# A change to a kernel

A Trainium2 kernel in Tile. Each change is traced through the code before it is run; then its result is given, and at the end why.

## The inputs

From the reference program:

~~~python
D_MODEL = 1024
BATCH = 1
SEQ = 256
DEPTH = 2
GRID_W = 64
CTX_LEN = 256
NA_HEADS = 8
NA_HEAD_DIM = 64
NA_KH = 8
NA_KW = 16
NA_W = NA_HEADS * NA_HEAD_DIM
MLA_HEADS = 8
MLA_NOPE = 64
MLA_ROPE = 32
MLA_V = 64
MLA_Q_LORA = 256
MLA_KV_LORA = 128
MLA_OUT_W = MLA_HEADS * MLA_V
ROPE_THETA = 10000.0
Q_BLOCK = 128
MIX_W = NA_W + MLA_OUT_W
IN_COLS = 3 * NA_W + MLA_Q_LORA + MLA_KV_LORA + MLA_ROPE
SPLITS = [NA_W, 2 * NA_W, 3 * NA_W, 3 * NA_W + MLA_Q_LORA, 3 * NA_W + MLA_Q_LORA + MLA_KV_LORA]
POOL_WINDOWS = (2, 4, 8, 16)
POOL_GROUPS = len(POOL_WINDOWS)
POOL_GROUP = D_MODEL // POOL_GROUPS
FFN_DIM = 2816
N_EXPERTS = 8
TOP_K = 2
EXPERT_DIM = 3584
N_ATTN_LAYERS = (DEPTH + 1) // 2
N_POOL_LAYERS = DEPTH // 2
DEEPNORM_ALPHA = (2 * DEPTH) ** 0.25
DEEPNORM_BETA = (8 * DEPTH) ** -0.25
LN_EPS = 1e-5
RMS_EPS = 1e-6
kernel_name = 'hybrid_na_mla_pool_moe_trunk'
_drawn_inputs = setup_inputs
def setup_inputs(seed: int = 0) -> dict:
    key = jax.random.key(seed)
    ks = iter(jax.random.split(key, 40))
    def nrm(shape, scale):
        return jax.random.normal(next(ks), shape, jnp.float32) * scale
    D = D_MODEL
    beta = DEEPNORM_BETA
    return {
        'x': nrm((BATCH, SEQ, D), 1.0),
        'c': nrm((BATCH, D), 1.0),
        'ctx': nrm((BATCH, CTX_LEN, D), 1.0),
        'c_ctx': nrm((D,), 1.0),
        'mod_w': nrm((DEPTH, D, 6 * D), D ** -0.5),
        'mod_b': nrm((DEPTH, 6 * D), 0.02),
        'ln1_g': 1.0 + nrm((DEPTH, D), 0.02),
        'ln1_b': nrm((DEPTH, D), 0.02),
        'ln2_g': 1.0 + nrm((DEPTH, D), 0.02),
        'ln2_b': nrm((DEPTH, D), 0.02),
        'attn_w_in': nrm((N_ATTN_LAYERS, D, IN_COLS), D ** -0.5),
        'na_rel_bias': nrm((N_ATTN_LAYERS, NA_HEADS, 2 * NA_KH - 1, 2 * NA_KW - 1), 0.5),
        'mla_q_norm': 1.0 + nrm((N_ATTN_LAYERS, MLA_Q_LORA), 0.02),
        'mla_w_q_up': nrm((N_ATTN_LAYERS, MLA_Q_LORA, MLA_HEADS * (MLA_NOPE + MLA_ROPE)), MLA_Q_LORA ** -0.5),
        'mla_kv_norm': 1.0 + nrm((N_ATTN_LAYERS, MLA_KV_LORA), 0.02),
        'mla_w_kv_up': nrm((N_ATTN_LAYERS, MLA_KV_LORA, MLA_HEADS * (MLA_NOPE + MLA_V)), MLA_KV_LORA ** -0.5),
        'attn_w_out': nrm((N_ATTN_LAYERS, MIX_W, D), MIX_W ** -0.5 * beta),
        'ffn_w_gate': nrm((N_ATTN_LAYERS, D, FFN_DIM), D ** -0.5),
        'ffn_w_up': nrm((N_ATTN_LAYERS, D, FFN_DIM), D ** -0.5),
        'ffn_w_down': nrm((N_ATTN_LAYERS, FFN_DIM, D), FFN_DIM ** -0.5 * beta),
        'pool_w': nrm((N_POOL_LAYERS, POOL_GROUPS, POOL_GROUP, POOL_GROUP), POOL_GROUP ** -0.5 * beta),
        'pool_scale': 1.0 + nrm((N_POOL_LAYERS, D), 0.02),
        'moe_router': nrm((N_POOL_LAYERS, D, N_EXPERTS), D ** -0.5),
        'moe_w_gate': nrm((N_POOL_LAYERS, N_EXPERTS, D, EXPERT_DIM), D ** -0.5),
        'moe_w_up': nrm((N_POOL_LAYERS, N_EXPERTS, D, EXPERT_DIM), D ** -0.5),
        'moe_w_down': nrm((N_POOL_LAYERS, N_EXPERTS, EXPERT_DIM, D), EXPERT_DIM ** -0.5 * beta),
    }
def setup_inputs(seed=0):
    import zlib
    import numpy as np
    out = dict(_drawn_inputs(seed))
    spreads = {}
    factors = {'na_rel_bias': 4.786, 'mla_q_norm': 8.0, 'mla_kv_norm': 8.0, 'pool_scale': 23.898}
    for name, (base, spread) in spreads.items():
        noise = np.random.default_rng([zlib.crc32(name.encode()), seed]).standard_normal(out[name].shape)
        drawn = base * np.exp(spread * noise) if base else spread * noise
        out[name] = __import__('jax').numpy.asarray(drawn.astype(out[name].dtype))
    for name, factor in factors.items():
        out[name] = (out[name] * factor).astype(out[name].dtype)
    return out
~~~

## The kernel

This version passes the check below. Parts that the changes do not touch are left out, as marked.

~~~python
from contextlib import ExitStack
import numpy as np
import concourse.bass as bass
import concourse.tile as tile
from concourse import mybir
F32 = mybir.dt.float32
F32R = mybir.dt.float32r
I32 = mybir.dt.int32
AF = mybir.ActivationFunctionType
OP = mybir.AluOpType
AX = mybir.AxisListType
PSUM = bass.MemoryType.PSUM
SP = mybir.EngineType.SP
PE = mybir.EngineType.PE
P = 128
D = 1024
KB = D // P
S = 256
# ... lines 19 to 78 left out
        self.tiles, self.m = tiles, m
# ... lines 80 to 83 left out
class Trunk:
    def __init__(self, tc, I, out, dbg=None):
        self.tc, self.nc, self.I, self.out, self.dbg = tc, tc.nc, I, out, dbg or {}
# ... lines 87 to 90 left out
        return self.psp.tile([P, 512], F32, name=name, bufs=1 if name == "o" else 3)
    def acc(self):
        return self.psa.tile([P, 512], F32, name="acc")
# ... lines 94 to 97 left out
        return pool.tile([P, 2048], F32, name="wt")
# ... lines 99 to 106 left out
    def rsqrt(self, v, n):
# ... lines 108 to 112 left out
        V.tensor_scalar(y.bitcast(I32), i, -1.0, float(0x5f3759df), op0=OP.mult, op1=OP.add)
        for _ in range(3):
            V.tensor_mul(t, y, y)
            V.scalar_tensor_tensor(t, t, -0.5, v, op0=OP.mult, op1=OP.mult)
            V.scalar_tensor_tensor(y, t, 1.5, y, op0=OP.add, op1=OP.mult)
        return y
    def split(self, hi, lo, src, eng=None):
        nc = self.nc
        nc.scalar.copy(hi, src)
        return (eng or nc.vector).tensor_sub(lo, src, hi.bitcast(F32))
    def mm3(self, out, lh, ll, rh, rl, start, stop):
        nc = self.nc
        nc.tensor.matmul(out, lh, rh, start=start, stop=False, skip_group_check=True)
        nc.tensor.matmul(out, lh, rl, start=False, stop=False, skip_group_check=True)
        return nc.tensor.matmul(out, ll, rh, start=False, stop=stop, skip_group_check=True)
    def transposes(self, dst, srcs, copy, pool=None):
        nc = self.nc
        t = (pool or self.ps)()
        for j, s in enumerate(srcs):
            nc.tensor.transpose(t[0:s.shape[1], j * P:(j + 1) * P], s, self.ident)
        copy(dst, t)
    def new_stats(self):
        return self.sm.tile([P, NT, 2], F32, name="bmv")
    def rstd(self, mv):
# ... lines 137 to 141 left out
        V.scalar_tensor_tensor(nb, mv[:, :, 0], -1.0, r, op0=OP.mult, op1=OP.mult)
# ... lines 143 to 150 left out
    def build(self):
        tc, nc, I = self.tc, self.nc, self.I
        with ExitStack() as st:
# ... lines 154 to 167 left out
            self.ident = cst[:, C_ID:C_ID + P]
# ... lines 169 to 176 left out
    def columns(self, dst, vecs):
        n = dst.shape[1]
        row = self.const.tile([n, P], F32, name=f"row{n}")
        at = 0
# ... lines 181 to 185 left out
        self.nc.tensor.transpose(t[:, 0:n], row, self.ident[0:n, 0:n])
        self.nc.vector.tensor_copy(dst, t[:, 0:n])
    def vectors(self):
        nc, I = self.nc, self.I
# ... lines 190 to 199 left out
        nc, I = self.nc, self.I
# ... lines 201 to 211 left out
    def mod_tile(self, w):
# ... lines 213 to 215 left out
        raw = self.mp.tile([P, 512], F32, name="raw")
        nc.scalar.copy(raw, t)
        return raw
    def mod_sums(self, t, w):
        for k in range(8):
            q = k % 4
            self.nc.tensor.matmul(t[q * 32:q * 32 + 32], self.cS[:, k], w[k], start=(k < 4), stop=(k >= 4),
                                  skip_group_check=True)
    def mod_cols(self, raw, dst, bias):
        nc = self.nc
        t = self.ps()
        for j in range(4):
            nc.tensor.matmul(t[:, 2 * j:2 * j + 2], raw[:, j * P:(j + 1) * P], self.cst[:, C_SELT:C_SELT + 2],
                             start=(j == 0), stop=True, skip_group_check=True)
        nc.vector.tensor_add(dst, t[:, 0:8].rearrange("p (j v) -> p j v", v=2), bias[:, :, None].to_broadcast([P, 4, 2]))
    def mod_issue(self, layer, n, finish, pool=None, on_pe=False):
        nc, I = self.nc, self.I
# ... lines 233 to 236 left out
        acc = None if on_pe else self.mp.tile([P, 512], F32, name="raw")
        job = self.mod_parts(w, mb, acc, finish)
# ... lines 239 to 242 left out
    def mod_parts(self, w, mb, acc, finish):
        nc = self.nc
        if acc is None:
            t = self.ps()
            self.mod_sums(t, w)
            acc = self.mp.tile([P, 512], F32, name="raw")
            nc.vector.tensor_add(acc, t, mb)
            yield
            finish(acc, None, self.four)
            return
        for k in range(8):
            nc.vector.scalar_tensor_tensor(acc, w[k], self.ccol[:, k:k + 1], mb if k == 0 else acc, op0=OP.mult, op1=OP.add)
            if k % 2:
                yield
        finish(acc, self.mod_bank, self.ones)
# ... lines 258 to 266 left out
    def sum_rows(self, dst):
        def finish(acc, bank, rows):
            nc = self.nc
            t = self.ps(bank)
            nc.tensor.matmul(t, rows, acc, start=True, stop=True)
            nc.scalar.copy(dst, t)
        return finish
    def sum_cols(self, dst):
        def finish(acc, bank, rows):
            nc = self.nc
            t = self.ps(bank)
            for j in range(4):
                nc.tensor.matmul(t[:, j:j + 1], acc[:, j * P:(j + 1) * P], rows[:, 0:1], start=(j == 0), stop=True,
                                 skip_group_check=True)
            nc.vector.tensor_copy(dst, t[:, 0:4])
        return finish
    def layer0_attention(self):
        tc, nc, I = self.tc, self.nc, self.I
# ... lines 285 to 287 left out
        with ExitStack() as st:
# ... lines 289 to 307 left out
            def turn_x(x, c0, k2s, copy):
                for k2 in k2s:
                    self.transposes(xT[:, 2 * k2:2 * k2 + 2, c0:c0 + S], [x[:, tt, (2 * k2 + u) * P:(2 * k2 + u + 1) * P] for u in range(2) for tt in range(2)],
                                    lambda d, t: copy(d, t.rearrange("p (u q) -> p u q", u=2)))
            turn_x(xl, 0, range(4), nc.scalar.copy)
# ... lines 313 to 321 left out
            def modulated(half):
                for k in range(half * 4, half * 4 + 4):
                    h = tmp.tile([P, 512], F32, name="sc", bufs=4)
                    nc.vector.tensor_scalar(h[:, 0:S], xT[:, k, 0:S], mcol[:, 1, k, 0:1], mcol[:, 0, k, 0:1], op0=OP.mult, op1=OP.add)
# ... lines 326 to 351 left out
            outs = [(tt, self.acc(), 0 if tt < 2 else 256) for tt in range(4)]
# ... lines 353 to 362 left out
            for tt, t, c0 in outs:
                nc.scalar.copy(lat[:, tt, c0:416], t[:, c0:416])
# ... lines 365 to 368 left out
            junk = tmp.tile([P, S], F32, name="sc", bufs=4)
# ... lines 370 to 373 left out
            nc.vector.tensor_scalar(ss[:, 0:2], ss[:, 0:2], 1.0 / 256, RMS_EPS, op0=OP.mult, op1=OP.add)
            nc.vector.tensor_scalar(ss[:, 2:6], ss[:, 2:6], 1.0 / 128, RMS_EPS, op0=OP.mult, op1=OP.add)
            rs = self.rsqrt(ss, 6)
            for tt in range(4):
                if tt < 2:
                    nc.vector.tensor_scalar(lat[:, tt, 0:256], lat[:, tt, 0:256], rs[:, tt:tt + 1], None, op0=OP.mult)
                nc.vector.tensor_scalar(lat[:, tt, 256:384], lat[:, tt, 256:384], rs[:, 2 + tt:3 + tt], None, op0=OP.mult)
# ... lines 381 to 404 left out
            qcT = ap.tile([P, 2, S], F32, name="qcT")
            kvT = ap.tile([P, 512], F32, name="kvT")
            KT = ap.tile([96, 8, 512], F32, name="t16")
            QT = ap.tile([96, 8, S], F32, name="o8")
            def latents():
                for b in range(2):
                    self.transposes(qcT[:, b], [lat[:, tt, b * P:(b + 1) * P] for tt in range(2)],
                                    lambda d, t: nc.vector.tensor_scalar(d, t[:, 0:S], self.vcol[:, 48 + b:49 + b], None, op0=OP.mult))
                self.transposes(kvT, [lat[:, tt, 256:384] for tt in range(4)],
                                lambda d, t: nc.vector.tensor_scalar(d, t, self.vcol[:, 50:51], None, op0=OP.mult))
            def latent_keys():
                krT = tmp.tile([32, 512], F32, name="sc", bufs=4)
                self.transposes(krT, [lat[:, tt, 384:416] for tt in range(4)], lambda d, t: nc.vector.tensor_copy(d, t[0:32]))
                for h in range(8):
                    nc.gpsimd.tensor_copy(KT[64:96, h], krT)
                for h2 in range(4):
                    t = self.ps()
                    for u in range(2):
                        nc.tensor.matmul(t[u * 64:u * 64 + 64], wkv[:, 2 * h2 + u, 0:64], kvT, start=True, stop=True,
                                         skip_group_check=True)
                    for u in range(2):
                        nc.scalar.copy(KT[0:64, 2 * h2 + u], t[u * 64:u * 64 + 64])
            qn2 = ap.tile([P, 2048], F32, name="va")
            def latent_queries(tt):
                qn = qn2[:, tt * 1024:tt * 1024 + 768].rearrange("p (h f) -> p h f", f=96)
                for g in range(2):
                    t = self.ps()
                    for b in range(2):
                        nc.tensor.matmul(t[:, 0:384], qcT[:, b, tt * P:(tt + 1) * P], wq[:, b, g * 384:(g + 1) * 384],
                                         start=(b == 0), stop=(b == 1))
                    nc.scalar.copy(qn[:, g * 4:g * 4 + 4], t[:, 0:384].rearrange("p (h f) -> p h f", f=96))
                rope(qn[:, :, 64:96], tt, 8)
                return qn
            def turn_queries(qn, tt):
                for g in range(2):
                    self.transposes(QT[:, g * 4:g * 4 + 4, tt * P:(tt + 1) * P], [qn[:, g * 4 + j] for j in range(4)],
                                    lambda d, t: nc.scalar.copy(d, t[0:96].rearrange("p (h q) -> p h q", h=4)))
            qaT = ap.tile([P, 4, S], F32, name="qaT")
            kaT = ap.tile([P, 4, 512], F32, name="kaT")
            for j in range(4):
                t = self.ps()
                transposed(w, j, t, S)
                nc.vector.tensor_scalar(qaT[:, j], t[:, 0:S], 0.125, None, op0=OP.mult)
                if j == 0:
                    next_mod()
                if j == 2:
                    latents()
            w = wn
            wv = self.stream_rows(w_in[:, :, 1024:1536])
            next_mod()
            qns = []
            for j in range(4):
                t = self.ps()
                transposed(w, j, t, 512)
                nc.scalar.copy(kaT[:, j], t)
                if j < 2:
                    qns.append(latent_queries(j))
                if j == 1:
                    latent_keys()
                    next_mod()
                if j > 1:
                    turn_queries(qns[j - 2], j - 2)
            rb = I["na_rel_bias"]
            brev = [self.stream_slot()[:, 0:1536] for _ in range(2)]
            for rr in range(2):
                for h in range(8):
                    nc.sync.dma_start(brev[h // 4][rr * 64:rr * 64 + 64, (h % 4) * 384:(h % 4 + 1) * 384].rearrange("p (a b) -> p a b", a=6),
                                      bass.AP(tensor=rb.tensor, offset=rb.offset + h * 465 + (5 - rr) * 31 - 48,
                                              ap=[[1, 64], [31, 6], [1, 64]]))
            next_mod()
            va = ap.tile([P, 4, 512], F32, name="va")
            bias = ap.tile([P, 3200], F32, name="lw")[:, 0:3072].rearrange("p (h a b) -> p h a b", h=8, a=6)
            mask = self.cst[:, C_MASK:C_MASK + 64]
            bflat = bias.rearrange("p h a b -> p (h a) b")
            def bias_block(j):
                t = self.ps()
                nc.tensor.matmul(t, self.cst[:, C_REV:C_REV + P], brev[j // 3][:, (j % 3) * 512:(j % 3 + 1) * 512], start=True, stop=True)
                nc.vector.tensor_add(bflat[:, j * 8:j * 8 + 8], t.rearrange("p (a b) -> p a b", a=8),
                                     mask[:, None, :].to_broadcast([P, 8, 64]))
            self.rotate_o = False
            w_out = I["attn_w_out"][0].rearrange("(k p) f -> p k f", p=P)
# ... lines 486 to 491 stand in the diff
                    blk, u, qt = units[i + n]
                    h = (blk % 4) * 2 + u
                    qs = slice(qt * P, (qt + 1) * P)
                    if blk < 4:
                        nc.tensor.matmul(s_ps[n], qaT[u * 64:u * 64 + 64, blk, qs], kaT[u * 64:u * 64 + 64, blk], start=True, stop=False,
                                         skip_group_check=True)
                    else:
                        nc.tensor.matmul(s_ps[n], QT[:, h, qs], KT[:, h], start=True, stop=True)
                for n in range(2):
                    blk, u, qt = units[i + n]
                    if blk < 4:
                        nc.tensor.matmul(s_ps[n][:, 0:S], self.ident,
                                         bias[:, (blk % 4) * 2 + u, 2 - 2 * qt:6 - 2 * qt].rearrange("p a b -> p (a b)"),
                                         start=False, stop=True, skip_group_check=True)
                for n in range(2):
                    softmax(i + n, s_ps[n])
            def softmax(i, s_ps):
                blk, u, qt = units[i]
                h = (blk % 4) * 2 + u
                nmax = self.sm.tile([P, 1], F32, name="nmax", bufs=4)
                sc = tmp.tile([P, 512], F32, name="sc", bufs=4)
                scale = 1.0
                nc.vector.reduce_max(nmax, s_ps, axis=AX.X, negate=True)
                if blk >= 4:
                    scale = MLA_SCALE
                    nc.vector.tensor_scalar(nmax, nmax, scale, None, op0=OP.mult)
# ... lines 518 to 531 stand in the diff
                for kt in range(4):
                    for u in range(2):
                        h = (blk % 4) * 2 + u
                        nc.tensor.matmul(o_ps[u * 64:u * 64 + 64, 0:S], v[:, kt, h * 64:h * 64 + 64], PTs[blk, u][:, kt],
                                         start=(kt == 0), stop=(kt == 3), skip_group_check=True)
                self.split(oH[:, blk], oL[:, blk], o_ps[:, 0:S])
            def out_stream(half):
                hs = slice(half * 512, (half + 1) * 512)
                for b in (4, 0):
                    w = self.stream(w_out[:, b:b + 4, hs])
                    nc.gpsimd.tensor_mul(w, w, g1[:, None, hs].to_broadcast([P, 4, 512]))
                    ws[half, b] = w
            def out_split(half, blk, hl, eng=None):
                self.split(hl[:, 0], hl[:, 1], ws[half, blk // 4 * 4][:, blk % 4], eng)
                wp[half, blk] = hl
            def project(half, n):
                blk = blocks[n]
                w = wp[half, blk]
                for tt in range(2):
                    self.mm3(y_ps[tt][half], oH[:, blk, tt * P:(tt + 1) * P], oL[:, blk, tt * P:(tt + 1) * P], w[:, 0], w[:, 1],
                             n == 0, n == KB - 1)
            outs = [(tt, self.acc(), 0) for tt in range(4)]
            def meanwhile(k2):
                if k2 in (1, 2):
                    scores(2 * k2 - 2)
                if k2 > 1:
                    next_mod()
            natural(wv, 512, outs, meanwhile)
            for tt, t, _ in outs:
                nc.scalar.copy(va[:, tt], t)
            vm = e8k(0)
            oH = e8k(1, F32R).rearrange("p a (b q) -> p (a b) q", q=S)
            oL = e8k(2, F32R).rearrange("p a (b q) -> p (a b) q", q=S)
            for tt in range(4):
                t = self.acc()
                nc.tensor.matmul(t, kvT[:, tt * P:(tt + 1) * P], wkv[:, :, 64:128], start=True, stop=True)
                nc.scalar.copy(vm[:, tt], t)
            y_ps = [[self.acc()] for tt in range(2)]
            out_stream(0)
            later, w0 = [], e8k(3, F32R)
            for i, (blk, u, qt) in enumerate(units):
                if i in (8, 16, 26):
                    self.mod_finish(int(i < 26), "o")
                    if mods:
                        self.mod_issue(*mods.pop(0))
                if i in (2, 4, 6, 8, 10, 12):
                    bias_block(i // 2 - 1)
                if i % 2 == 0 and i + 4 < len(units):
                    scores(i + 4)
                turn(i)
                if i % 4 == 0 and i:
                    values(units[i - 1][0])
                if i % 4 == 2:
                    if i > 4:
                        project(0, i // 4 - 1)
                    out_split(0, blk, w0[:, 2 * (i // 4 % 2):2 * (i // 4 % 2) + 2])
                if i == 16:
                    out_stream(1)
                if i == 19:
                    places = [ap.tile([P, 8, 512], F32R, name="t16"), ap.tile([P, 4, 512], F32R, name="o8"), e8k(0, F32R)]
                    later = [t[:, 2 * j:2 * j + 2] for t in places for j in range(t.shape[1] // 2)]
                if i > 20 and later:
                    out_split(1, blocks[8 - len(later)], later.pop(0), nc.gpsimd)
            self.ffn_first = self.ffn_load(0)
            self.ffn_parts = []
            for w in self.ffn_first[:2]:
                t = self.stream_slot().bitcast(F32R).rearrange("p (i k f) -> p i k f", i=2, k=KB)
                self.split(t[:, 0], t[:, 1], w[:, :, 0:P])
                self.ffn_parts.append((t[:, 0], t[:, 1]))
            self.pe_order = ExitStack()
            self.pe_order.enter_context(tc.manual_schedule(engines={PE}))
            values(blocks[-1])
            project(0, KB - 1)
            for tt in range(2):
                y_ps[tt].append(self.acc())
            for n in range(KB):
                project(1, n)
            t = self.ps("o")
            for i in range(4):
                nc.tensor.matmul(t, self.ones, self.cst[:, 0:512], start=True, stop=True)
# ... lines 612 to 615 left out
            for tt in range(2):
                nc.vector.tensor_scalar(xl[:, tt, 0:512], xl[:, tt, 0:512], mv[:, tt, 0:1], r[:, tt:tt + 1], op0=OP.subtract, op1=OP.mult)
# ... lines 618 to 627 left out
        I, f0 = self.I, c * 256
# ... lines 629 to 648 left out
    def ffn_back(self, a, wd, accs, first, last, tmp, eng, bufs=12):
# ... lines 650 to 657 left out
    def dense_chunk(self, hT, wg, wu, wd, bws, accs, first, last, tmp):
        nc = self.nc
        for j, bw in enumerate(bws):
            t = self.ps()
            for w, c0 in ((wg, 0), (wu, S)):
                for k in range(KB):
                    nc.tensor.matmul(t[0:bw, c0:c0 + S], w[k][:, j * P:j * P + bw], hT[k],
                                     start=(k == 0), stop=(k == KB - 1), skip_group_check=True)
# ... lines 666 to 672 left out
    def residual_stats(self, x, y, alpha=ALPHA, order=((0, 0), (0, 1), (1, 0), (1, 1))):
# ... lines 674 to 676 left out
        for tt, h in order:
# ... lines 678 to 680 left out
            else:
                nc.vector.scalar_tensor_tensor(z, z, alpha, y(tt, h), op0=OP.mult, op1=OP.add)
# ... lines 683 to 686 left out
    def layer0_ffn_and_rest(self, xn1):
        tc, nc, I = self.tc, self.nc, self.I
        with ExitStack() as st0:
# ... lines 690 to 694 left out
            with ExitStack() as st:
# ... lines 696 to 705 left out
                for k2 in range(4):
                    for j, (u, tt) in enumerate((u, tt) for u in range(2) for tt in range(2)):
                        nc.tensor.transpose(zp[k2][:, j * P:(j + 1) * P], xn1[:, tt, (2 * k2 + u) * P:(2 * k2 + u + 1) * P], self.ident)
                zs = {}
                def modulated(k2, u, on_vector):
# ... lines 711 to 714 left out
                    if on_vector:
                        nc.vector.tensor_scalar(d, t, self.ab[:, 0, k:k + 1], self.ab[:, 1, k:k + 1], op0=OP.mult, op1=OP.add)
                    else:
                        nc.scalar.activation(d, t, AF.Identity, bias=self.ab[:, 1, k:k + 1], scale=self.ab[:, 0, k:k + 1])
                def hi(k2):
                    nc.scalar.copy(h2H[:, 2 * k2:2 * k2 + 2], zs[k2].rearrange("p (u q) -> p u q", u=2))
# ... lines 721 to 741 left out
                nc.gpsimd.tensor_scalar(self.four, self.ones, self.cst[:, C_SELT:C_SELT + 1], None, op0=OP.mult)
# ... lines 743 to 748 left out
                def between(c):
# ... lines 750 to 761 left out
                    if c == 5:
                        self.vcol2 = fp.tile([P, 32], F32, name="vcol2")
                        t = self.ps()
                        nc.tensor.transpose(t[:, 0:32], self.vrow2, self.ident[0:32, 0:32])
# ... lines 766 to 797 left out
                accs = [[self.acc() for h in range(2)] for tt in range(2)]
# ... lines 799 to 801 left out
                def back(j, a, wd, m):
                    end = self.ffn_back(a, wd[:, m], accs, j in (0, LASTC), j in (LASTC - 1, NJ - 1), tmp, None)
                    if j == LASTC - 1:
                        for h in range(2):
                            hs = slice(h * 512, (h + 1) * 512)
                            for tt in range(2):
                                z = tmp.tile([P, 512], F32, name="z", bufs=2)
                                nc.vector.tensor_mul(z, accs[tt][h], self.g2[:, hs])
                                nc.vector.scalar_tensor_tensor(x[:, tt, hs], x[:, tt, hs], ALPHA, z, op0=OP.mult, op1=OP.add)
# ... lines 811 to 856 left out
                def norm(mv, r, nb):
                    for tt in range(2):
                        nc.vector.tensor_scalar(x[:, tt, hf(0)], x[:, tt, hf(0)], mv[:, tt, 0:1], r[:, tt:tt + 1], op0=OP.subtract, op1=OP.mult)
                        nc.scalar.activation(x[:, tt, hf(1)], x[:, tt, hf(1)], AF.Identity, bias=nb[:, tt:tt + 1], scale=r[:, tt:tt + 1])
                yp = [[self.acc() for h in range(2)] for tt in range(2)]
                m2.append(sums(1))
                norm(mv, r, nb)
                for h in range(2):
                    for tt in range(2):
                        nc.tensor.matmul(yp[tt][h], alpha, rows["b"][:, hf(h)], start=True, stop=False, skip_group_check=True)
                mixT = fp.tile([P, KB, S], F32, name="hT")
                A = self.A
                for c2 in range(KB // 2):
                    t = self.ps()
                    for u in range(2):
                        c = 2 * c2 + u
                        cs = slice(c * P, (c + 1) * P)
                        nc.tensor.matmul(t[:, u * S:(u + 1) * S], x[:, 0, cs], A[:, 0, c // 2], start=True, stop=False, skip_group_check=True)
                        nc.tensor.matmul(t[:, u * S + 120:(u + 1) * S], x[:, 1, cs], A[:, 1, c // 2, 120:S], start=False, stop=True,
                                         skip_group_check=True)
                    for u in range(2):
                        c = 2 * c2 + u
                        nc.vector.scalar_tensor_tensor(mixT[:, c], t[:, u * S:(u + 1) * S], self.ab1[:, 0, c:c + 1], m2[c // 4][:, c % 4],
                                                       op0=OP.mult, op1=OP.add)
# ... lines 881 to 884 left out
                def mix(h, tt):
                    for gg in range(2):
                        g = 2 * h + gg
                        for b in range(2):
                            nc.tensor.matmul(yp[tt][h][:, gg * S:(gg + 1) * S], mixT[:, 2 * g + b, tt * P:(tt + 1) * P], self.pw[:, g, b],
                                             start=False, stop=(b == 1), skip_group_check=True)
# ... lines 891 to 908 left out
        nc, I = self.nc, self.I
# ... lines 910 to 928 left out
    def to_h3(self, dst, src, k, eng=None):
        if eng:
            eng.tensor_scalar(dst, src, self.ab2[:, 0, k:k + 1], self.ab2[:, 1, k:k + 1], op0=OP.mult, op1=OP.add)
            return
        self.nc.scalar.activation(dst, src, AF.Identity, bias=self.ab2[:, 1, k:k + 1], scale=self.ab2[:, 0, k:k + 1])
    def moe(self, xn, g2b, head, order_of_pe, order_of_all):
        tc, nc, I = self.tc, self.nc, self.I
# ... lines 936 to 966 left out
        for k2 in range(4):
            for j, (u, tt) in enumerate((u, tt) for u in range(2) for tt in range(2)):
                nc.tensor.transpose(zp[k2][:, j * P:(j + 1) * P], xn[:, tt, (2 * k2 + u) * P:(2 * k2 + u + 1) * P], self.ident)
# ... lines 970 to 973 left out
        hi = lambda k2: nc.scalar.copy(hdp(k2)[0], zv(k2))
# ... lines 975 to 992 left out
        part = self.acc()
        V.memset(part[:, 0:S], 0.0)
        for k in range(KB):
            q = k % 4
            nc.tensor.matmul(part[q * 32:q * 32 + E, 0:S], self.rt[:, k], zs[k // 2][:, (k % 2) * S:(k % 2 + 1) * S], start=(k < 4), stop=(k >= 4),
                             skip_group_check=True)
# ... lines 999 to 1001 left out
        t = self.acc()
        for tt in range(2):
            nc.tensor.matmul(t[:, tt * E:(tt + 1) * E], ps8[:, tt], cst[:, C_SUM8:C_SUM8 + E], start=True, stop=True,
                             skip_group_check=True)
# ... lines 1006 to 1032 left out
        t = self.acc()
        nc.tensor.matmul(t[:, 0:8], ones, sel[:, 0], start=True, stop=False, skip_group_check=True)
        nc.tensor.matmul(t[:, 0:8], ones, sel[:, 1], start=False, stop=True, skip_group_check=True)
        tp = self.acc()
        nc.tensor.matmul(tp[:, 0:8], cst[:, C_TRI:C_TRI + P], sel[:, 0], start=True, stop=True, skip_group_check=True)
        nc.tensor.matmul(tp[:, 8:16], cst[:, C_TRI:C_TRI + P], sel[:, 1], start=True, stop=False, skip_group_check=True)
        nc.tensor.matmul(tp[:, 8:16], ones, sel[:, 0], start=False, stop=True, skip_group_check=True)
# ... lines 1040 to 1044 left out
        V.scalar_tensor_tensor(key, cnt, 8.0, e8, op0=OP.mult, op1=OP.add)
# ... lines 1046 to 1058 left out
        V.scalar_tensor_tensor(p1, pos, 1.0, sel, op0=OP.add, op1=OP.mult)
# ... lines 1060 to 1084 left out
        def leftover():
# ... lines 1086 to 1090 left out
            V.tensor_scalar(cntr, cntr, 0.125, None, op0=OP.mult)
# ... lines 1092 to 1131 left out
        def gather(pr, which):
# ... lines 1133 to 1140 left out
            for k2 in range(KB // 2):
                t = self.ps()
                for u in range(2):
                    for tt in range(2):
                        nc.tensor.matmul(t[:, u * W:(u + 1) * W], xn[:, tt, (2 * k2 + u) * P:(2 * k2 + u + 1) * P], sl[:, tt, a:b],
                                         start=(tt == 0), stop=(tt == 1), skip_group_check=True)
# ... lines 1147 to 1155 left out
        def scatter_side(pi, pr):
            pr.sg = gat.tile([P, 2, NT, P], F32, name="sgT")
            pr.packs = []
            for n, members in enumerate(PACKS[pi]):
# ... lines 1160 to 1163 left out
                for tt in range(2):
                    g1h = tmp.tile([P, P], F32, name="g1h", bufs=1)
                    o = 0
                    for i in members:
                        r, off, M, _ = pr.info[i]
                        V.tensor_scalar(g1h[:, o:o + M], iota[:, off:off + M], pos_r[:, tt, r:r + 1],
                                        gate_r[:, tt, r:r + 1], op0=OP.is_equal, op1=OP.mult)
                        o += M
                    nc.tensor.transpose(t[0:rows, tt * P:(tt + 1) * P], g1h[:, 0:rows], self.ident)
# ... lines 1173 to 1200 left out
        def finish_last(i):
# ... lines 1202 to 1210 left out
            if n == 0:
                self.rotate_o = False
                pr.ts = [[self.acc(), self.acc()], [self.acc(), self.ps("o")]]
                for tt in range(2):
                    for h in range(2):
                        nc.tensor.matmul(pr.ts[tt][h], self.ident, ymoe[:, tt, h * 512:(h + 1) * 512], start=True, stop=False)
# ... lines 1217 to 1258 left out
        def spread(j):
            spreads.append(t := self.acc())
            g = gat.tile([P, NT, 224], F32, name="sl")[:, :, 0:P]
            for tt in range(2):
                V.tensor_copy(g[:, tt].rearrange("p (e f) -> p e f", e=2), gate[:, tt, 2 * j:2 * j + 2, None].to_broadcast([P, 2, HEAD]))
                nc.tensor.matmul(t[:, tt * P:(tt + 1) * P], g[:, tt], self.ident, start=True, stop=True, skip_group_check=True)
# ... lines 1265 to 1282 left out
        accs = [[self.acc() for h in range(2)] for tt in range(2)]
# ... lines 1284 to 1291 left out
        def residual():
            for tt in range(2):
                for h in range(2):
# ... lines 1295 to 1297 left out
                    V.scalar_tensor_tensor(ymoe[:, tt, hs], y, ALPHA, ymoe[:, tt, hs], op0=OP.mult, op1=OP.add)
                    V.scalar_tensor_tensor(ymoe[:, tt, hs], r_b[:, hs], ALPHA, ymoe[:, tt, hs], op0=OP.mult, op1=OP.add)
# ... lines 1300 to 1305 left out
        for n, (pi, c, r, i) in enumerate(steps):
# ... lines 1307 to 1313 left out
            if c == 0:
                pr.dacc[i] = [self.acc() for _ in range(2 if pr.info[i][2] == P else 1)]
# ... lines 1316 to 1336 left out
        for tt in range(2):
            for h in range(2):
                nc.scalar.copy(ymoe[:, tt, h * 512:(h + 1) * 512], ts[tt][h])
# ... lines 1340 to 1343 left out
        with tc.If(flag != 0):
            with tc.For_i(0, E, 1) as e:
# ... lines 1346 to 1348 left out
                accs = [[self.acc() for h in range(2)] for tt in range(2)]
                for c in range(NC):
                    self.dense_chunk(h3T, *chunk_load(e, c), block(c), accs, c == 0, c == NC - 1, tmp)
                for tt in range(2):
                    for h in range(2):
                        hs = slice(h * 512, (h + 1) * 512)
                        y = tmp.tile([P, 512], F32, name="a")
                        V.scalar_tensor_tensor(y, accs[tt][h], exg[:, tt, 0:1], g2b[:, hs], op0=OP.mult, op1=OP.mult)
# ... lines 1357 to 1365 left out
    def last_norm(self, y, sts, rows):
# ... lines 1367 to 1369 left out
        z = self.spool.tile([P, 2048], F32, name="wt").rearrange("p (t d) -> p t d", t=NT)
# ... lines 1371 to 1374 left out
        for tt in (1, 0):
            for h in (1, 0):
                hs = slice(h * 512, (h + 1) * 512)
                o = z[:, tt, hs]
                if tt + h < 2:
                    V.scalar_tensor_tensor(o, y[tt][h], mv[:, tt, 0:1], g[:, hs], op0=OP.subtract, op1=OP.mult)
                    V.scalar_tensor_tensor(o, o, r[:, tt:tt + 1], b[:, hs], op0=OP.mult, op1=OP.add)
# ... lines 1382 to 1387 left out
    def unit_front(self, xg, xp, M, wg, wu, bws, tmp):
# ... lines 1389 to 1406 left out
        for k in range(KB):
            for i, w in enumerate((wg, wu)):
                for q, (f0, f1) in enumerate(cols):
                    b = i * 64 + q * M
                    nc.tensor.matmul(t[b:b + M, 0:f1 - f0], xg[:, k], w[k][:, f0:f1],
                                     start=(k == 0), stop=(k == KB - 1), skip_group_check=True)
# ... lines 1413 to 1418 left out
    def unit_turn(self, a, M, bws, tmp):
        nc = self.nc
        t = self.ps()
        if M == P:
            aL = tmp.tile([P, 4, P], F32R, name="aT")
            aH = tmp.tile([P, 4, P], F32R, name="aH", bufs=1)
            for b, bw in enumerate(bws):
                nc.tensor.transpose(t[0:bw, b * P:(b + 1) * P], a[:, b * P:b * P + bw], self.ident)
# ... lines 1427 to 1434 left out
        for b in range(nb):
            bw = short if b == nb - 1 else P
            nc.tensor.transpose(t[0:bw, b * 64:(b + 1) * 64], a[0:64, b * P:b * P + bw], self.ident[0:64, 0:64])
        if short < P:
            nc.vector.tensor_copy(aT[:, 0:nb - 1, 0:64], t[:, 0:(nb - 1) * 64].rearrange("p (b q) -> p b q", q=64))
            f = 0
            if M == 32:
                f = M
                nc.tensor.transpose(t[:, nb * 64:nb * 64 + M], a[0:M, P:2 * P], self.ident[0:M, 0:M])
# ... lines 1444 to 1448 left out
    def unit_back(self, aT, M, wd, bws, dacc, first, last, tmp):
# ... lines 1450 to 1462 left out
        for j, bw in enumerate(bws):
            q, b = j // nb, j % nb
            for q2 in range(nd):
                nc.tensor.matmul(dacc[0][q2 * M:(q2 + 1) * M, 0:Dn], aT[0:bw, b, q * M:(q + 1) * M],
                                 wd[j][0:bw, q2 * Dn:(q2 + 1) * Dn],
                                 start=(first and j == 0), stop=(last and j == 3), skip_group_check=True)
# ... lines 1469 to 1486 left out
~~~

## The check

Each version is built for the chip and then run in the instruction-level simulator with its race detector on. The run must end, and the outputs must be finite and agree with the reference within bounds. A version can fail by a data race, a semaphore race, a deadlock, NaN or inf, wrong values, a read of memory that it has not written, or a refusal by the build. The simulator fills memory that was never written with NaN and refuses most reads of bytes that still belong to an earlier tile. Tile gives a tile its slot at its first write; tiles of one tag take their slots in the order in which the code first writes them, while other ready work may be reordered; a deadlock over slots is found when the kernel is built. The race detector takes semaphore waits and drains, with what follows from them, as order. Queue order serves between TensorE's matmuls and transposes, except in the row-tile case below; on another engine it does not order a compute instruction's write after an earlier compute instruction's read, whatever the distance. It also counts as data races, when nothing orders them, two engines on one PSUM bank and 32-partition quadrant, reads included; two matmuls from different row tiles of one tiling mode into one bank and quadrant; and two Pool instructions in which different Q7 cores both read or both write the same 16 partitions, the cores being counted from each operand's start partition. A wait on an engine's compute instruction covers its earlier compute instructions. Most reads of SBUF or PSUM bytes last written under another tensor's name are refused, padding included.

## Change 1, to the kernel above

~~~diff
--- before.py
+++ after.py
@@ -486,6 +486,7 @@
             blocks = (4, 5, 6, 7, 0, 1, 2, 3)
             units = [(blk, u, qt) for blk in blocks for qt in range(2) for u in range(2)]
             scs, PTs, ws, wp = {}, {}, {}, {}
+            dgs = ap.tile([P, 4, P], F32, name="qcT")
             def scores(i):
                 s_ps = [self.ps() for _ in range(2)]
                 for n in range(2):
@@ -518,14 +519,17 @@
                 den = self.sm.tile([P, 1], F32, name="den", bufs=4)
                 nc.scalar.activation(sc, s_ps, AF.Exp, bias=nmax, scale=scale, accum_out=den)
                 nc.vector.reciprocal(den, den)
-                nc.vector.tensor_scalar(sc, sc, den, None, op0=OP.mult)
+                nc.vector.tensor_scalar(dgs[:, i % 4], self.ident, den, None, op0=OP.mult)
                 scs[i] = sc
             def turn(i):
                 blk, u, qt = units[i]
                 if (blk, u) not in PTs:
                     PTs[blk, u] = tmp.tile([P, 4, S], F32, name="PT", bufs=5)
-                self.transposes(PTs[blk, u][:, :, qt * P:(qt + 1) * P], [scs[i][:, kt * P:(kt + 1) * P] for kt in range(4)],
-                                lambda d, t: nc.scalar.copy(d, t.rearrange("p (k q) -> p k q", k=4)), self.acc)
+                t = self.acc()
+                for kt in range(4):
+                    nc.tensor.matmul(t[:, kt * P:(kt + 1) * P], scs[i][:, kt * P:(kt + 1) * P], dgs[:, i % 4], start=True, stop=True,
+                                     skip_group_check=True)
+                nc.scalar.copy(PTs[blk, u][:, :, qt * P:(qt + 1) * P], t.rearrange("p (k q) -> p k q", k=4))
             def values(blk):
                 o_ps = self.ps("o")
                 v = va if blk < 4 else vm
~~~

### Trace

1. The hunks.
- Hunk 1 adds `dgs`, shape [128, 4, 128] F32, in pool `ap` under the tag `qcT`.
- Hunk 2, `softmax(i)`: the in-place scaling of `sc` goes. VectorE writes `ident * den` into `dgs[:, i % 4]`.
- Hunk 2, `turn(i)`: four transposes become four matmuls, `scs[i]` block as stationary and `dgs[:, i % 4]` as moving, into one `self.acc()` bank. The ScalarE copy to `PTs` stays.

2. Is the algebra right? A matmul gives `lhsT.T @ rhs`. With lhsT = sc[q, k] and rhs = diag(1/den)[q, q'], out[k, q'] = sc[q', k] / den[q']. That is the transposed, normalised probability block. `tensor_scalar(dgs, ident, den)` scales row q of the identity by `den[q]`, after `reciprocal(den, den)`. The formula holds provided the diagonal belongs to the same unit as `scs[i]`.

3. Is the tag shared safely? `qcT` is [128, 2, 256] F32, 2048 bytes per partition. `dgs` is 4 × 128 × 4 = 2048 bytes, so the slot does not grow. The last reader of `qcT` is the matmul in `latent_queries(j)`, called for `j < 2` in the `kaT` loop. The first write of `dgs` is in `scores(0)` inside `meanwhile`, later in the code. The `bufs` of `ap` is in lines left out. Even with one slot the release of `qcT` waits on nothing that reads `dgs`, so no slot cycle forms.

4. Are the operands legal? The VectorE op reads `ident` from SBUF, takes a [128, 1] F32 pointer scalar and writes SBUF, all from partition 0. Each matmul has F32 operands with K = 128, M = 128, N = 128, and writes 128 columns of a 512-column bank.

5. Does `start=True` four times in one bank hurt? The Trainium skill, "PSUM — Partial Sum Buffer", states that a first matmul clears the written-bits of the bank and leaves the data. Each block is a single matmul with `start=True, stop=True` on its own columns `kt * P`. Nothing accumulates afterwards, and the copy reads all 512 written columns.

6. Who writes each slot of `dgs`, and when in code order? `scores(i)` ends with `softmax(i + n, s_ps[n])` for n = 0, 1. `units` has 8 × 2 × 2 = 32 entries.
- `meanwhile(1)`: `scores(0)` writes slots 0 and 1 for units 0 and 1.
- `meanwhile(2)`: `scores(2)` writes slots 2 and 3 for units 2 and 3.
- The body of `natural` is left out; the loop never calls `scores(0)` or `scores(2)`, so the passing `turn(0)` to `turn(3)` need these calls.
All four slots are written under the name of `dgs` before any read.

7. Is the slot still the unit's own when `turn(i)` reads it? The loop has `if i % 2 == 0 and i + 4 < len(units): scores(i + 4)` and only then `turn(i)`.
- i = 0: `scores(4)` writes slot 4 % 4 = 0 with unit 4 and slot 5 % 4 = 1 with unit 5. `turn(0)` then reads slot 0, which holds 1/den of unit 4.
- i = 1: no `scores`. `turn(1)` reads slot 1, unit 5's.
- i = 2: `scores(6)` overwrites slots 2 and 3. `turn(2)` and `turn(3)` read units 6 and 7.
- i = 14: `scores(18)` writes slots 2 and 3. `turn(14)` reads unit 18, a neighbourhood head, for an MLA unit.
- i = 26: `scores(30)` is the last call. `turn(26)` and `turn(27)` read units 30 and 31.
- i = 28 to 31: 28 + 4 < 32 is false. Slots 0 to 3 hold units 28, 29, 30, 31, which are correct.
`dgs` is one tile, so Tile follows the code order: the read in `turn(i)` is made to depend on the write from `softmax(i + 4)`. Units 0 to 27 are normalised by the denominator of unit i + 4, the same query rows of the head two further on. Up to six diagonals are live, and four slots exist.

8. Is that a race instead? The write for unit i + 4 follows the reads of `turn(i - 4)` in code order and precedes those of `turn(i)`. Tile tracks both on the tile and emits the waits. For unit 4 the previous access is VectorE's own write of unit 0, never read. The order is defined; the content is wrong.

9. Does a new wait close a cycle? `turn(0)` now waits on `softmax(4)`. That needs an `sc` slot, `bufs=4`, held by units 0 to 3. Step 8 skipped this. `sc` of unit 4 takes its slot at its first write, the Exp activation, and needs the `sc` of one of units 0 to 3 released. For unit 0's, that release needs the matmuls of `turn(0)`, which read `scs[0]`. Those matmuls now read `dgs[:, 0]`, written from `den` of unit 4, the `accum_out` of that same Exp. The chain through unit 0: Exp(4) waits on slot, slot waits on `turn(0)`, `turn(0)` waits on `dgs` write 4, which waits on Exp(4). Before the change `turn(0)` read only `scs[0]` and `ident`, so the scheduler could run it first. Slots 0 to 3 are held by units 0 to 3, and each is freed only by a `turn` that depends on units 4 to 7. None frees.

10. The wrong denominators of step 7 are certain but show only in a run. The slot cycle of step 9 follows from the printed `bufs=4` and holds on every schedule, and it is met at build time. The forecast is a deadlock over the `sc` slots, with wrong values behind it.

Verdict before the run: it deadlocks (chance of passing: 2 in 100).

### Result

The version deadlocked.

~~~text
DeadlockException: Deadlock detected!
Tile sc_1144 (needed by I-1148, InstActivation from kernel.py::520) is waiting for a slot of tag 'sc' (without tag= or offset=, a tile's tag is its name) of pool 'atmp' (bufs=4); all of that tag's slots are held by sc_1006, sc_1014, sc_958, sc_966.
Tile raw_1312 (needed by I-1313, InstTensorScalarPtr from kernel.py::254) is waiting for a slot of tag 'raw' (without tag= or offset=, a tile's tag is its name) of pool 'mp0' (bufs=2); all of that tag's slots are held by raw_1029, raw_1074.
Tile wt_1506 (needed by I-1507, InstDMACopy from kernel.py::102) is waiting for a slot of tag 'wt' (without tag= or offset=, a tile's tag is its name) of pool 'spool' (bufs=6); all of that tag's slots are held by wt_1132, wt_1135, wt_1307, wt_1309, wt_883, wt_884.
Tile w_1177 (needed by I-1179, InstMatmult from kernel.py::500) is waiting for a slot of tag 'w' (without tag= or offset=, a tile's tag is its name) of pool 'psp' (bufs=3); all of that tag's slots are held by w_1139, w_1140, w_1176.
If the tiles on a line above must be live at the same time, raise bufs= for their tag or give some of them another tag.
  line 1487, in kernel: with tile.TileContext(nc) as tc:
~~~

## Trying a fix

Step 9 found it: `sc_1144`, wanted by `I-1148` at line 520, is unit 4's; `sc_1006`, `sc_1014`, `sc_958` and `sc_966` belong to units 0 to 3. Step 7 gives the root, the early write into a shared slot of `dgs`.

~~~diff
--- before.py
+++ after.py
@@ -520,13 +520,14 @@
                 nc.scalar.activation(sc, s_ps, AF.Exp, bias=nmax, scale=scale, accum_out=den)
                 nc.vector.reciprocal(den, den)
-                nc.vector.tensor_scalar(dgs[:, i % 4], self.ident, den, None, op0=OP.mult)
-                scs[i] = sc
+                scs[i] = sc, den
             def turn(i):
                 blk, u, qt = units[i]
+                sc, den = scs[i]
+                nc.vector.tensor_scalar(dgs[:, i % 4], self.ident, den, None, op0=OP.mult)
                 if (blk, u) not in PTs:
                     PTs[blk, u] = tmp.tile([P, 4, S], F32, name="PT", bufs=5)
                 t = self.acc()
                 for kt in range(4):
-                    nc.tensor.matmul(t[:, kt * P:(kt + 1) * P], scs[i][:, kt * P:(kt + 1) * P], dgs[:, i % 4], start=True, stop=True,
+                    nc.tensor.matmul(t[:, kt * P:(kt + 1) * P], sc[:, kt * P:(kt + 1) * P], dgs[:, i % 4], start=True, stop=True,
                                      skip_group_check=True)
                 nc.scalar.copy(PTs[blk, u][:, :, qt * P:(qt + 1) * P], t.rearrange("p (k q) -> p k q", k=4))
~~~

Each diagonal is now written in `turn(i)` from that unit's own `den`, just before its matmuls, so no turn depends on unit i + 4. Its slot is reused at `turn(i + 4)`, after the read in code order. No space is added. The new risk is the longer life of `den` with `bufs=4`: `den` of unit i + 4 waits only for the diagonal of an earlier unit, which needs nothing of the later unit. Left-out lines and rounding leave a small risk. Chance of passing: 88 in 100.

The patched version passed the check.

The run confirms that the build completes and the outputs agree in the simulator; the version was not run on a chip. The patch cures the fault and keeps the diagonal matmuls in place of the scaling and the transposes. It gives up building a diagonal in `softmax`, ahead of its turn: the VectorE write now stands in code just before the matmuls. Raising only `bufs` of `sc` was not tested.

## Why change 1 failed

The rule comes from the check and the message: a tile takes its slot at its first write and waits until the uses of an earlier holder are over. The same call order and `bufs=4` stand in the passing kernel. What protected them was that `turn(i)` read nothing that `softmax(i + 4)` wrote, so it could be ordered ahead of the later unit's Exp.

On a chip. The build stops while the instructions are being ordered, so no program exists and nothing reaches a chip.

The trace in hindsight. Step 9 decided it, and step 7 had already found the code order behind it. Step 7 put unit i + 4 at the head two further on; for units 12 to 15 that is not so, since units 16 to 19 belong to neighbourhood heads 0 and 1. Step 6 rested on the left-out body of `natural`. Step 3 left the `bufs` of `ap` open and argued from one slot; the message lists no wait on tag `qcT`, and the patched version keeps that tag and builds, which bears step 3 out. The trace did not forecast the waits on `raw`, `wt` and `w`; the patch changes none of those tags, and the patched version builds. The wrong denominators of step 7 were never run, because the build stopped first; in the patched version each unit's own `den` makes its diagonal. Its pass supports the algebra, operands and `start=True` flags of steps 2, 4 and 5 in the simulator.

To carry over. When a change makes a pipelined consumer read a ring slot such as `dgs[:, i % 4]`, compare the ring size with the look-ahead and the code order of producer and consumer. If the later producer writes the slot first, check whether it needs a pool slot that only this consumer frees.
